# A change to a kernel

A Trainium2 kernel in raw Bass. Each change is traced through the code before it is run; then its result is given, and at the end why.

## The inputs

From the reference program:

~~~python
D_MODEL = 2048
BATCH = 1
SEQ = 256
DEPTH = 2
N_A = DEPTH // 2
N_B = DEPTH - N_A
POOL_WINDOWS = (2, 4, 8, 16)
N_POOL_GROUPS = len(POOL_WINDOWS)
POOL_GROUP = D_MODEL // N_POOL_GROUPS
N_HEADS = 16
QK_NOPE_DIM = 128
QK_ROPE_DIM = 64
QK_DIM = QK_NOPE_DIM + QK_ROPE_DIM
V_DIM = 128
Q_LORA_RANK = 512
KV_LORA_RANK = 512
ROPE_BASE = 10000.0
ATTN_SCALE = 1.0 / math.sqrt(QK_DIM)
Q_BLOCK = 128
FFN_MULT = 256
D_FF = ((8 * D_MODEL + 3 * FFN_MULT - 1) // (3 * FFN_MULT)) * FFN_MULT
NORM_EPS = 1e-6
POS_OFFSET_MAX = 4096
kernel_name = "yoco_pool_mla_hybrid"
_drawn_inputs = setup_inputs
def setup_inputs(seed: int = 0) -> dict:
    key = jax.random.key(seed)
    ks = jax.random.split(key, 24)
    f32 = jnp.float32
    def dense(k, shape, fan_in):
        return jax.random.normal(k, shape, f32) * (fan_in ** -0.5)
    def gain(k, shape):
        return 1.0 + 0.05 * jax.random.normal(k, shape, f32)
    x = jax.random.normal(ks[0], (BATCH, SEQ, D_MODEL), f32)
    positions = (jax.random.randint(ks[1], (BATCH, 1), 0, POS_OFFSET_MAX, dtype=jnp.int32)
                 + jnp.arange(SEQ, dtype=jnp.int32)[None, :])
    return {
        "x": x,
        "positions": positions,
        "pool_norm": gain(ks[2], (N_A, D_MODEL)),
        "pool_w": dense(ks[3], (N_A, N_POOL_GROUPS, POOL_GROUP, POOL_GROUP), POOL_GROUP),
        "pool_scale": gain(ks[4], (N_A, D_MODEL)),
        "kv_in_norm": gain(ks[5], (D_MODEL,)),
        "w_kv_a": dense(ks[6], (D_MODEL, KV_LORA_RANK + QK_ROPE_DIM), D_MODEL),
        "kv_latent_norm": gain(ks[7], (KV_LORA_RANK,)),
        "w_kv_b": dense(ks[8], (KV_LORA_RANK, N_HEADS * (QK_NOPE_DIM + V_DIM)), KV_LORA_RANK),
        "attn_norm": gain(ks[9], (N_B, D_MODEL)),
        "w_q_a": dense(ks[10], (N_B, D_MODEL, Q_LORA_RANK), D_MODEL),
        "q_latent_norm": gain(ks[11], (N_B, Q_LORA_RANK)),
        "w_q_b": dense(ks[12], (N_B, Q_LORA_RANK, N_HEADS * QK_DIM), Q_LORA_RANK),
        "w_o": dense(ks[13], (N_B, N_HEADS * V_DIM, D_MODEL), N_HEADS * V_DIM),
        "ffn_norm": gain(ks[14], (DEPTH, D_MODEL)),
        "w_gate": dense(ks[15], (DEPTH, D_MODEL, D_FF), D_MODEL),
        "w_up": dense(ks[16], (DEPTH, D_MODEL, D_FF), D_MODEL),
        "w_down": dense(ks[17], (DEPTH, D_FF, D_MODEL), D_FF),
        "final_norm": gain(ks[18], (D_MODEL,)),
    }
def setup_inputs(seed=0):
    import zlib
    import numpy as np
    out = dict(_drawn_inputs(seed))
    spreads = {}
    factors = {'kv_in_norm': 5.579, 'kv_latent_norm': 5.946, 'attn_norm': 8.0, 'q_latent_norm': 8.0}
    for name, (base, spread) in spreads.items():
        noise = np.random.default_rng([zlib.crc32(name.encode()), seed]).standard_normal(out[name].shape)
        drawn = base * np.exp(spread * noise) if base else spread * noise
        out[name] = __import__('jax').numpy.asarray(drawn.astype(out[name].dtype))
    for name, factor in factors.items():
        out[name] = (out[name] * factor).astype(out[name].dtype)
    return out
~~~

## The kernel

This version passes the check below. Parts that the changes do not touch are left out, as marked.

~~~python
from contextlib import ExitStack
import numpy as np
import concourse.bass as bass
from concourse import mybir
F32 = mybir.dt.float32
F32R = mybir.dt.float32r
I32 = mybir.dt.int32
ALU = mybir.AluOpType
ACT = mybir.ActivationFunctionType
P = 128
SEQ = 256
D_MODEL = 2048
D_FF = 5632
WINDOWS = (2, 4, 8, 16)
HEADS = 16
NOPE, ROPE, V_DIM = 128, 64, 128
LATENT = 512
ATTN_SCALE = 1.0 / float(np.sqrt(NOPE + ROPE))
EPS = 1e-6
DT = D_MODEL // P
LT = LATENT // P
GROUPS = len(WINDOWS)
GT = DT // GROUPS
PAD = max(WINDOWS)
HG = HEADS // 2
WARM_UP = 8
X_CUTS = (0, 1, 2, 4, 8, 12, 16)
# ... lines 28 to 34 stand in the diff
FH = PASS_TILES[-1]
RING_SLOTS = 8
PLAIN_SLOTS = 3
SPLIT_SLOTS = 4
TILES = 8
KTS = DT // 4
WIDE = 2 * P
COLS = 4 * P
LAST = D_MODEL // COLS
LAST_DT = DT - COLS // P
KPC = 2
LAST_CHUNKS = FH // KPC
Y_CUTS = (0, D_MODEL // 8, D_MODEL * 3 // 8, D_MODEL * 5 // 8, D_MODEL * 13 // 16, D_MODEL)
V_PIECES, A_PIECES = (0, 1, 2), (3, 4)
BODY = RING_SLOTS
C_IDENT = 0
C_MASK = C_IDENT + P
C_FREQ = C_MASK + 2 * P
C_SIGN = C_FREQ + 1
C_COLS = C_SIGN + 1
SPILL = P + PAD
BAND_IN = SPILL + P
B_FIRST, B_SECOND, B_LOW, B_COLS = 0, SEQ, SEQ + P, SEQ + P + PAD
G_POOL, G_SCALE, G_KV, G_ATTN, G_FFN0, G_FFN1, G_FINAL, G_LKV, G_LQ, G_COLS = (
    0, DT, 2 * DT, 3 * DT, 4 * DT, 5 * DT, 6 * DT, 7 * DT, 7 * DT + LT, 7 * DT + 2 * LT)
PRODUCTS = ("P1", "P5", "P6", "P2", "P7", "P3", "P4")
QUARTERS = ("W11", "W12", "W22", "W21")
READS = {"P1": "W11", "P5": "W11", "P6": "W11", "P2": "W21", "P7": "W12", "P3": "W22", "P4": "W21"}
def up_order(q):
    groups = PASS_GROUPS[q]
    seven = [("S", g, r, c) for g in range(groups) for r in PRODUCTS for c in range(2)]
    plain = [("P", p, c) for p in range(PASS_TILES[q] - 2 * groups) for c in range(4)]
    lead, tail = PASS_LEAD[q], PASS_TAIL
    order, mixed, done = plain[:lead], plain[lead:len(plain) - tail], 0
    for k, s in enumerate(seven):
        order.append(s)
        upto = (k + 1) * len(mixed) // len(seven)
        order += mixed[done:upto]
        done = upto
    return order + plain[len(plain) - tail:]
UP_ORDER = [up_order(q) for q in range(PASSES)]
PLAIN_TILES = [t - 2 * g for t, g in zip(PASS_TILES, PASS_GROUPS)]
PLAIN_BEFORE = [sum(PLAIN_TILES[:q]) for q in range(PASSES + 1)]
GROUPS_BEFORE = [sum(PASS_GROUPS[:q]) for q in range(PASSES + 1)]
UPS = [f"up{q}" for q in range(PASSES)]
DOWNS = [f"down{q}" for q in range(PASSES)]
def chunk_plan():
    chunks, tiles, c, t = {}, {}, 0, 0
    ffn = [((f"up{q}", len(UP_ORDER[q]), 2 * PLAIN_TILES[q]), (f"down{q}", 2 * DT, DT)) for q in range(PASSES)]
    first, second = sum(ffn[:LAYER_PASSES], ()), sum(ffn[LAYER_PASSES:], ())
    for name, nc_, nt in (
        ("pool", 2 * GROUPS, DT),
        *first,
        ("qa", 2 * LT, LT), ("kva", 2 * LT, LT), ("kpe", 2, 2),
        ("heads", 4 * HG, 8 * HG), ("wo", 2 * DT, DT),
        *second[:-1], (DOWNS[-1], 2 * LAST_DT, LAST_DT), ("last", LAST_CHUNKS, 2),
    ):
        chunks[name], tiles[name] = c, t
        c, t = c + nc_, t + nt
    chunks["end"] = c
    return chunks, tiles
CHUNK, TILE = chunk_plan()
def up_pass(n):
    for q in range(PASSES):
        if CHUNK[UPS[q]] <= n < CHUNK[DOWNS[q]]:
            return q
    return None
def up_step(n):
    q = up_pass(n)
    return None if q is None else UP_ORDER[q][n - CHUNK[UPS[q]]]
PLAIN_AT = [CHUNK[UPS[q]] + k for q in range(PASSES) for k, s in enumerate(UP_ORDER[q]) if s[0] == "P"]
PLAIN_NO = {n: k for k, n in enumerate(PLAIN_AT)}
GROUP_AT = {(GROUPS_BEFORE[q] + s[1], s[2], s[3]): CHUNK[UPS[q]] + k
            for q in range(PASSES) for k, s in enumerate(UP_ORDER[q]) if s[0] == "S"}
def raw_slot(n):
    s = up_step(n)
    if s is None:
        return n % RING_SLOTS
    if s[0] == "P":
        return RING_SLOTS + PLAIN_NO[n] % PLAIN_SLOTS
# ... lines 115 to 117 left out
def freed_by(g, w, c):
    return GROUP_AT[g, {"W11": "P2", "W12": "P7", "W22": "P3", "W21": "P4"}[w], c]
def wanted_by(g, w, c):
    return GROUP_AT[g, {"W11": "P1", "W12": "P1", "W22": "P5", "W21": "P2"}[w], c]
# ... lines 122 to 139 left out
def load_numbers():
    numbers, count, order = {}, [0] * (RING_SLOTS + PLAIN_SLOTS), []
    for n in range(CHUNK["end"]):
# ... lines 143 to 145 left out
        elif n == CHUNK[UPS[q]]:
# ... lines 147 to 167 left out
def trunk(nc, xT, positions, consts, bands, gains, pool_first, pool_w, w_kv_a, w_k_pe, w_q_a, w_kv_k, w_kv_v, w_q_nope, w_q_pe,
          w_o, w_plain, w_group, w_down_first, w_down_rest, w_last, final_gain, out):
    with ExitStack() as ctx:
# ... lines 171 to 245 left out
        ps = ctx.enter_context(nc.psum_tensor("ps", [P, 8, 512], F32))
# ... lines 247 to 266 left out
        part_copied = sem("part_copied")
        part_summed = sem("part_summed")
        part_gated = sem("part_gated")
        part_product = sem("part_product")
        part_turned = sem("part_turned")
# ... lines 272 to 274 left out
        lo_ready = sem("lo_ready")
# ... lines 276 to 362 left out
        def _(sp):
            def load(n, src, i=None):
# ... lines 365 to 374 left out
                elif before >= 0:
# ... lines 376 to 468 left out
        def _(pe):
# ... lines 470 to 513 left out
                if by_rows:
                    for s in range(2):
                        mm = pe.matmul(ps[:, STATS, SEQ + 2 * s:SEQ + 2 * s + 2], square_sum[:, s * P:(s + 1) * P],
                                       ones[:, 0:2], start=False, stop=(s == 1))
                mm.then_inc(stats_summed, 1)
            pe.wait_ge(ones_ready, 1)
            for _ in range(WARM_UP):
                pe.matmul(ps[:, SCORES, 0:P], ones[:, :], ones[:, :], start=True, stop=True)
            def pool_product(g, half):
                c = 2 * g + half
                for j in range(2):
                    kt = 2 * half + j
                    pe.wait_ge(w_part[c] if c < 2 and j == 0 else landed[c], 16)
                    pe.wait_ge(pool_gained, GT * g + kt + 1)
                    for s in range(2):
                        if kt == 0 and g == 3:
                            pe.wait_ge(z_ready, 2 * (g - 2) + s + 1)
                        mm = pe.matmul(ps[:, product_bank(g, s), :], x_pool[:, GT * g + kt, s * P:(s + 1) * P],
                                       raw[:, c, j * GT * P:(j + 1) * GT * P], start=(kt == 0), stop=(kt == GT - 1))
                mm.then_inc(chunks_used, 1)
            def token_squares():
                pe.wait_ge(quarter_ready, 4)
                for s in range(2):
                    mm = pe.matmul(ps[:, s, 0:2], x_square[:, DT - GT, s * P:(s + 1) * P], ones[:, 0:2],
                                   start=True, stop=True)
                mm.then_inc(stats_summed, 1)
            def mix(g):
                pe.wait_ge(z_ready, 2 * g + 2)
                for j in range(GT):
                    t = GT * g + j
                    if t >= 4 and t not in (12, 13):
                        pe.wait_ge(evacuated, t - 3)
                    bank = mix_bank(t)
                    first_hi, first_lo = (z[:, g % 2, 0, part, j * P:(j + 1) * P] for part in range(2))
                    second_hi, second_lo = (z[:, g % 2, 1, part, j * P:(j + 1) * P] for part in range(2))
                    pe.matmul(ps[:, bank, 0:SEQ], first_hi, band[:, g, B_FIRST:B_FIRST + SEQ], start=True, stop=False)
                    pe.matmul(ps[:, bank, 0:SPILL], first_lo, band[:, g, B_FIRST:B_FIRST + SPILL], start=False,
                              stop=False)
                    pe.matmul(ps[:, bank, 0:PAD], first_hi, band[:, g, B_LOW:B_LOW + PAD], start=False, stop=False)
                    pe.matmul(ps[:, bank, P:SEQ], second_hi, band[:, g, B_SECOND:B_SECOND + P], start=False,
                              stop=False)
                    pe.matmul(ps[:, bank, P:SEQ], second_lo, band[:, g, B_SECOND:B_SECOND + P], start=False,
                              stop=True).then_inc(mixed, 1)
            pool_product(0, 0)
            pool_product(0, 1)
            pool_product(1, 0)
            pool_product(1, 1)
            pool_product(2, 0)
            token_squares()
            pool_product(2, 1)
            pe.wait_ge(band_ready, 3)
            mix(0)
            pool_product(3, 0)
            pe.wait_ge(band_ready, 6)
            mix(1)
            pool_product(3, 1)
            mix(2)
            def plain_chunk(q, k):
                _, p, c = UP_ORDER[q][k]
                n, t, half = CHUNK[UPS[q]] + k, TILE[UPS[q]] + 2 * p + c // 2, c % 2
                pe.wait_ge(lo_ready, made(n))
                if half == 0:
                    bank_free(t)
                for j in range(TILES):
                    kt = half * TILES + j
                    mm = product3(n, j, t % 4, xg[:, kt, :], kt == 0, kt == DT - 1)
                mm.then_inc(chunks_used, 1)
            def group_chunk(q, k):
                _, number, r, c = UP_ORDER[q][k]
                n, g = CHUNK[UPS[q]] + k, GROUPS_BEFORE[q] + number
                s = n % SPLIT_SLOTS
                pe.wait_ge(lo_ready, made(n))
                if c == 0:
                    if r == "P1" and g >= 2:
                        pe.wait_ge(part_product, 4 * (g - 1))
                    elif r == "P5":
                        pe.wait_ge(mix_ready, 4 * (q // LAYER_PASSES + 1))
                        if g >= 1:
                            pe.wait_ge(part_summed, 3 * g)
                    elif r == "P6":
                        pe.wait_ge(part_copied, 3 * g + 1)
                    elif r == "P7":
                        pe.wait_ge(part_copied, 3 * g + 3)
                    elif r == "P3":
                        pe.wait_ge(part_copied, 3 * g + 2)
                    elif r == "P4":
                        pe.wait_ge(part_summed, 3 * g + 2)
                if r in ("P5", "P3"):
                    dst = ps[:, PAIR, 0:WIDE]
                elif r == "P2":
                    dst = ps[:, PAIR, WIDE:]
                else:
                    dst = ps[:, chain_bank(g), 0:WIDE]
                for j in range(KTS):
                    kt = c * KTS + j
                    if r in MIXES:
                        x_hi, x_lo = (mix_hi_lo[:, MIXES.index(r), kt, part, :] for part in range(2))
                    else:
                        first = P if r == "P4" else 0
                        of = kt if r == "P1" else TILES + kt
                        x_hi, x_lo = (xg[:, of, part * SEQ + first:part * SEQ + first + P] for part in range(2))
                    wh, wl = (w[:, s, j * WIDE:(j + 1) * WIDE] for w in (w_hi, w_lo))
                    pe.matmul(dst, x_hi, wh, start=(kt == 0 and r in ("P1", "P5")), stop=False,
                              skip_group_check=True)
                    pe.matmul(dst, x_hi, wl, start=False, stop=False, skip_group_check=True)
                    mm = pe.matmul(dst, x_lo, wh, start=False, stop=(kt == TILES - 1),
                                   skip_group_check=True)
                mm.then_inc(chunks_used, 1)
            def turn_parts(g):
                pe.wait_ge(part_product, 4 * g + 4)
                if g >= 1:
                    pe.wait_ge(group_ready, g)
                else:
                    pe.wait_ge(const_landed, 16)
                for k, at in enumerate((0, 3, 1, 2)):
                    mm = pe.transpose(ps[:, STATS, k * P:(k + 1) * P], part[:, at, P:], const[:, C_IDENT:C_IDENT + P])
                mm.then_inc(part_turned, 1)
            def act_wait(q, kt):
                groups = PASS_GROUPS[q]
                if kt >= 2 * groups:
                    pe.wait_ge(act_ready, PLAIN_BEFORE[q] + kt - 2 * groups + 1)
                elif kt % 2 == 0:
                    pe.wait_ge(group_ready, GROUPS_BEFORE[q] + kt // 2 + 1)
            def ffn(q, xg_before=None, stats=None):
                n0, t0 = CHUNK[UPS[q]], TILE[UPS[q]]
                begin = 0
                if q % LAYER_PASSES == 0:
                    begin = 4
                    if q == 0:
                        first_tiles(n0, t0, xg_before, (0,))
                        mix(GROUPS - 1)
                        first_tiles(n0, t0, xg_before, (1, 2, 3))
                    else:
                        first_tiles(n0, t0, xg_before)
                for k in range(begin, len(UP_ORDER[q])):
                    if stats is not None and k == 5:
                        sum_over_partitions(stats, by_rows=True)
                    g = ended(q, k - 4, "P4")
                    if g is not None:
                        turn_parts(g)
                    if UP_ORDER[q][k][0] == "P":
                        plain_chunk(q, k)
                    else:
                        group_chunk(q, k)
                n0, t0, kts = CHUNK[DOWNS[q]], TILE[DOWNS[q]], PASS_TILES[q] // 2
                if q == PASSES - 1:
                    return
                long_tile(n0, t0, act, kts, each=lambda kt: act_wait(q, kt))
                for d in range(1, 4):
                    long_tile(n0 + 2 * d, t0 + d, act, kts)
                with pe.Fori(0, DT // 4 - 1) as i:
                    for d in range(4):
                        long_tile(n0 + BODY + 2 * d, t0 + 4 + d, act, kts, i, 4)
            ffn(0, 0, 1)
            ffn(1)
            ffn(2)
            for m in range(LT):
                long_tile(CHUNK["qa"] + 2 * m, TILE["qa"] + m, xg, TILES,
                          each=(lambda kt: pe.wait_ge(xg_ready, DT + kt + 1)) if m == 0 else None)
                if m == 0:
                    sum_over_partitions(2)
            for m in range(LT):
                long_tile(CHUNK["kva"] + 2 * m, TILE["kva"] + m, xk, TILES,
                          each=(lambda kt: pe.wait_ge(xg_ready, 2 * DT + kt + 1)) if m == 0 else None)
                if m == 1:
                    sum_over_partitions(3)
            def latent_stats():
                pe.wait_ge(squares_added, squares_before(5))
# ... lines 682 to 885 left out
        def _(sc):
            def split(n, i=None):
# ... lines 888 to 894 left out
                else:
# ... lines 896 to 898 left out
                    elif of == "P6":
                        sc.wait_ge(second_sum, 2 * g + c + 1)
                    elif of == "P7":
                        sc.wait_ge(third_sum[c], 16 * (g + 1))
                    elif of == "P4":
# ... lines 904 to 975 left out
            def plain_act(q, p):
                sc.wait_ge(product_ready, PLAIN_BEFORE[q] + p + 1)
                nc.scalar.activation(act[:, 2 * PASS_GROUPS[q] + p, 0:SEQ], product[:, :], ACT.Copy).then_inc(act_hi, 1)
            def part_copy(q, k, g, at, src):
# ... lines 980 to 982 left out
                nc.scalar.activation(part[:, at, :], src, ACT.Copy).then_inc(part_copied, 1)
            def part_gate(q, g, number, at, minus, s):
                sc.wait_ge(row_rstd_ready, q // LAYER_PASSES + 1)
                sc.wait_ge(part_summed, 3 * g + number)
# ... lines 987 to 1002 left out
            def ffn(q, stats=None):
                for k in range(len(UP_ORDER[q])):
# ... lines 1005 to 1011 left out
                    for at in times(q, k):
# ... lines 1013 to 1030 left out
                        g = ended(q, at - 1, "P2")
# ... lines 1032 to 1255 left out
        def _(ve):
# ... lines 1257 to 1345 left out
            def split_up(n):
# ... lines 1347 to 1353 left out
                elif step[2] == "P5":
# ... lines 1355 to 1367 left out
            def plain_act(q, p):
                f = 2 * PASS_GROUPS[q] + p
# ... lines 1370 to 1372 left out
            def part_sum(q, k, g, copied, at, src):
                ve.wait_ge(chunks_used, done_at(q, k))
                ve.wait_ge(part_copied, 3 * g + copied)
                nc.vector.tensor_tensor(part[:, at, :], src, part[:, at, :], ALU.add).then_inc(part_summed, 1)
# ... lines 1377 to 1402 left out
            def mix_step(q, k):
# ... lines 1404 to 1406 left out
                elif k == 7:
                    corner(q, 6, 0, 1)
                elif k == 8:
                    corner(q, 7, TILES, 1)
                elif k == 9:
                    mix_sum(q, 0, 7, 7, 6, ALU.subtract)
                elif k == 10:
                    mix_sum(q, 1, 6, 4, 6, ALU.subtract)
                elif k == 11:
                    mix_sum(q, 2, 4, 4, 7, ALU.add)
                elif k == 12:
                    mix_low(q, 0)
                elif k == 13:
                    corner(q, 5, TILES, 0)
                elif k == 14:
                    mix_low(q, 1)
                elif k == 15:
                    mix_sum(q, 3, 5, 4, 5, ALU.subtract)
                elif k == 16:
                    mix_low(q, 2)
                elif k == MIX_STEPS - 1:
# ... lines 1428 to 1439 left out
            def ffn(q, stats=None, xg_before=None):
                for k in range(len(UP_ORDER[q])):
# ... lines 1442 to 1446 left out
                    for at in times(q, k):
# ... lines 1448 to 1456 left out
                        g = ended(q, at, "P2")
# ... lines 1458 to 1465 left out
                        g = ended(q, at - 2, "P2")
# ... lines 1467 to 1740 left out
        def _(gp):
# ... lines 1742 to 1798 left out
            def group_sums(q):
                for g in range(GROUPS_BEFORE[q], GROUPS_BEFORE[q + 1]):
# ... lines 1801 to 1803 left out
                    for c in range(2):
                        gp.wait_ge(lo_ready, made(GROUP_AT[g, "P2", c]))
# ... lines 1806 to 1872 left out
def kernel(**inputs):
# ... lines 1874 to 1887 left out
    for q in range(PASSES):
        layer = q // LAYER_PASSES
        for step in UP_ORDER[q]:
            if step[0] == "P":
# ... lines 1892 to 1895 left out
                w = halves[("w_gate", "w_up")[of_up]][layer, part, :, :, starts[q] + 2 * PASS_GROUPS[q] + p]
                plain_rows.append(w.transpose(1, 0, 2).reshape(P, TILES * P))
        for g in range(PASS_GROUPS[q]):
# ... lines 1899 to 1941 left out
~~~

## The check

Each version is built for the chip and then run in the instruction-level simulator with its race detector on. The run must end, and the outputs must be finite and agree with the reference within bounds. A version can fail by a data race, a semaphore race, a deadlock, NaN or inf, wrong values, a read of memory that it has not written, or a refusal by the build. The simulator fills memory that was never written with NaN and refuses most reads of bytes that still belong to an earlier tile. The race detector takes semaphore waits and drains, with what follows from them, as order. Queue order serves between TensorE's matmuls and transposes, except in the row-tile case below; on another engine it does not order a compute instruction's write after an earlier compute instruction's read, whatever the distance. It also counts as data races, when nothing orders them, two engines on one PSUM bank and 32-partition quadrant, reads included; two matmuls from different row tiles of one tiling mode into one bank and quadrant; and two Pool instructions in which different Q7 cores both read or both write the same 16 partitions, the cores being counted from each operand's start partition. A wait on an engine's compute instruction covers its earlier compute instructions. Most reads of SBUF or PSUM bytes last written under another tensor's name are refused, padding included.

## Change 1, to the kernel above

~~~diff
--- before.py
+++ after.py
@@ -28,7 +28,7 @@
 PASSES = 6
 LAYER_PASSES = PASSES // 2
 PASS_TILES = (16, 14, 14, 16, 14, 14)
-PASS_GROUPS = (2, 3, 3, 2, 3, 3)
+PASS_GROUPS = (2, 4, 4, 2, 4, 4)
 PASS_LEAD = (24, 4, 4, 24, 4, 4)
 PASS_TAIL = 7
 MIX_STEPS = 18
~~~

### Trace

1. The diff has one hunk, in the constants. `PASS_GROUPS` goes from (2, 3, 3, 2, 3, 3) to (2, 4, 4, 2, 4, 4). It moves `UP_ORDER`, `PLAIN_TILES`, `PLAIN_BEFORE`, `GROUPS_BEFORE`, chunk and tile numbers, group numbers `g` and their semaphore targets, the split between group and plain columns of `act`, and the host packing of weights. No buffer or bank constant is edited.

2. Order of passes 1, 2, 4 and 5. `seven` has 4·14 = 56 steps. `PASS_TILES[q] - 2 * groups` = 6, so there are 24 plain chunks: lead 4, tail 7, 13 mixed. The pass has 80 chunks; it had 42 + 32 = 74. At k = 55, 56·13//56 = 13, so all 13 mixed chunks are emitted, one of them after the last P4. Nothing is dropped.

3. Do slot and bank phases survive? Pass 1 begins at chunk 8 + 76 + 32 = 116 and its down part at 196, formerly 190. `s = n % SPLIT_SLOTS` follows n, and the Fori body advances 8 chunks a trip, a multiple of 4 and of 8. A pass's plain tiles drop from 16 to 12, still a multiple of 4, so `t % 4` keeps its phase. Closed.

4. `act` columns: groups fill 0..7 and plain p = 0..5 fills 8..13 through `2 * PASS_GROUPS[q] + p`. In `act_wait`, kt = 0, 2, 4, 6 wait for four groups and kt = 8..13 wait for `PLAIN_BEFORE[q] + kt - 8 + 1`. The last index 13 lies within 14 tiles, and pass 0 uses 16. Closed.

5. Does the last group still get turned? The last P4 is at index 80 − 9 = 71. `ended(q, k - 4, "P4")` gives the turn at k = 75, below 80. Then kt = 6 of the down part can have its `group_ready`. Closed.

6. Density is the real change. Formerly a plain chunk followed every c = 1 step of these passes; now there is one per about 4.3 group steps. Can a product's wait become circular? With P1 at K, K+1 and no plain chunk between: P6 at K+4 waits `3 * g + 1` copies, the copy after P1; P7 at K+8 waits three copies; P3 at K+10 waits two; P4 at K+12 waits `3 * g + 2` sums. By the chain (P1, P6, P7, P4 in one bank; P5, P3 in the other) the third copy would follow P6 and the second sum P7. Each then still has at least two PE chunks between source and consumer. The four split slots let the splitting engines run past that point if `times` lags by a few steps. `times` is left out.

7. Can the turn block the next group? Let P4 end at e. The next P5 can start at e+3, waiting `part_summed, 3 * g` (all sums of earlier groups, the last after P3). The turn stands before chunk e+4, and the next P6 is at e+5 at the earliest. So even if a copy of the next P1 must wait for `part_turned`, the turn precedes the chunk that needs that copy. The copy's own waits are left out.

8. Do shifted offsets collide? The Scalar stream uses `ended(q, at - 1, "P2")` and the Vector stream `ended(q, at - 2, "P2")`. P7 now may end two steps after P2, formerly at least three, so that Vector step can share an iteration with P7's sum. The P2 sum is issued earlier, and `part_gate` waits by count, so either order inside the iteration serves if the P2 product needs only the P2 gate. The body is left out; this is the weakest point. Pass 0 already has P2's second chunk directly before P7 (7·17//28 = 4 and 8·17//28 = 4), so that adjacency itself was met.

9. Banks: P1 waits `part_product, 4 * (g - 1)` from g = 2, so all products of groups through g − 2 are finished before their chain bank is reused. `turn_parts` waits `4 * g + 4` and `group_ready, g` before STATS is overwritten. Both use the global g, now up to 19, and need no group total.

10. Loads: each quarter is freed by the current group's P2, P7, P3 or P4 and wanted by the next group's P1, P1, P5 or P2. W21 is the tightest: freed by P4 and wanted by the following P2, with P1, P5 and P6 between. The relation per group is unchanged. The emission order in `load_numbers` is partly left out, but it takes positions from `GROUP_AT`.

11. Values: one more seven-product group per pass computes the same product with hi/lo splits; only rounding changes a little. The host loops take `PASS_GROUPS[q]`, so packing follows.

12. No fault is found. The riskiest new access is the next group's P1 result entering `part` sooner after P4; the turn at e+4 ahead of P6 at e+5 closes it on PE. The remaining risk is a deadlock from a denser order in the unprinted schedules. The forecast is a pass.

Verdict before the run: it passes the check (chance of passing: 70 in 100).

### Result

The version failed with a data race.

~~~text
PsumBankConflict: PSUM bank conflict (core 0): PE WRITE(ps) and the earlier Activation READ(ps) both use PSUM bank 6, partitions 0-31, and nothing orders them: the earlier instruction is Activation instruction #301 and engine PE is only synchronized with Activation instructions through #300.
Prior Instruction I-13296 : ACT Activation wait:S[part_turned]>=4 out=[dt.float32@part_set+512:[[1024, 128], [1, 256]]] in=[dt.float32@ps_set+3072:[[4096, 128], [1, 256]], 0, 1, 0] func=ActivationFunctionType.Copy  update:S[part_copied]++1
Current Instruction I-4078 :  PE Matmult wait:S[lo_ready]>=154 out=[dt.float32@ps_set+3328:[[4096, 128], [1, 256]]] in=[dt.float32r@w_hi_set+1024:[[4096, 128], [1, 256]], dt.float32r@xg_49_set+4096:[[8192, 128], [1, 128]]] start_tensor_calc=False stop_tensor_calc=False tile_size=(128, 128) tile_position=(0, 0) 
~~~

## Trying a fix

The earlier side is a Scalar copy from `ps[:, PAIR, 0:WIDE]` into `part`, waiting `part_turned` for 4: P5's copy for g = 4. The later side writes bank 6 from column 256, with `xg` at 4096 and `w_hi` at 1024: P2's first matmul, at step 45 of pass 1, chunk 161, slot 1. P2 has no count wait, and its `lo_ready` wait reaches only Activation #300. P5 ends at step 42; formerly a plain chunk always stood between P6 and P2. The `PASS_GROUPS` line made those chunks sparse. P2 must wait for the second copy, because disjoint columns still share a bank. P3 has the same slip: it writes beside the columns that P2's sum reads, yet waits only for copies, which P7's wait already covers.

~~~diff
--- before.py
+++ after.py
@@ -595,6 +595,8 @@
                     elif r == "P7":
                         pe.wait_ge(part_copied, 3 * g + 3)
+                    elif r == "P2":
+                        pe.wait_ge(part_copied, 3 * g + 2)
                     elif r == "P3":
-                        pe.wait_ge(part_copied, 3 * g + 2)
+                        pe.wait_ge(part_summed, 3 * g + 1)
                     elif r == "P4":
                         pe.wait_ge(part_summed, 3 * g + 2)
~~~

P2 now follows P5's copy, and P3 follows P2's sum. At the reported place Activation #300 is already ordered before P2, and #301 needs only P5 and a turn issued earlier on PE, so no cycle arises there. Each new wait has two PE chunks between source and consumer, as P6 and P7 have. The risk is a copy or sum placed later in the left-out schedules, or another hidden conflict of the denser order. Chance of passing: 79 in 100.

The patched version passed the check.

The run confirms both waits together: the race is gone and no deadlock follows; it was not run on a chip. P2's wait orders the reported pair and keeps the new groups. P3's wait was not tested alone, and that P2's sum reads its neighbouring columns and comes first is a guess at left-out lines. "always stood" is false for pass 0: its first group has that plain chunk inside P6.

## Why change 1 failed

The deciding rule, from the check and the skill's PSUM page, covers bank and quadrant, reads and disjoint columns included. Before the change at least four chunks stood between P5 and P2, so the copy was likely ahead of the split that `lo_ready` reports; the split code is left out. On a chip an overlap in time raises `PSUM_COLLISION` and spoils the read; not run.

The trace in hindsight. Step 6 went wrong: "P1, P6, P7, P4 in one bank; P5, P3 in the other" omits P2, although `elif r == "P2":` `dst = ps[:, PAIR, WIDE:]` is printed. It then counted gaps only for products that have a wait, and looked for circular waits rather than for a missing one. Step 9 went over bank reuse but named only P1 and the turn.

Counting the interleave per group, instead of "one per about 4.3 group steps", gives two chunks between P5 and P2 at g = 4, and three at g = 2, 3 and 5.

Step 12's residual risk, a deadlock, was the wrong kind, and the access that it called riskiest, the P1 result entering `part`, was not the one that raced. The counts of steps 2 to 5 stand on recount. Step 10 is wrong that W21 is the tightest quarter: it has three products between release and next use, while W12 (P7 to the next P1) and W22 (P3 to the next P5) have only two; this played no part in the failure.

To carry over. When an edit thins the filler between products that share a PSUM bank, list every writer of that bank and quadrant, its other columns included, and require that each is ordered after the earlier reads by other engines, by its own wait or by what follows from another. A gap of chunks is not an order: where the order hangs on a wait for something else, such as `lo_ready`, recount for every group, not on average, how far that wait reaches.
